# Forget-gate cumulative sum split into two half-sequence row groups and moved into the GLU stage, with its scratch pool relocated and the end of the SSM/gate stage rearranged

A Trainium2 kernel in Tile, reviewed for correctness before it was run.

## The reference

~~~python
import math
import jax, jax.numpy as jnp
from jax import lax
import numpy as np
D_MODEL = 1024
BATCH = 1
SEQ = 1024
DEPTH = 1
CHUNK = 64
N_META = 16
ATTN_HEADS = 8
ATTN_HEAD_DIM = 64
ATTN_WIDTH = ATTN_HEADS * ATTN_HEAD_DIM
Q_BLOCK = 128
SSM_WIDTH = 512
SSM_GROUP = 16
SSM_GROUPS = SSM_WIDTH // SSM_GROUP
SSM_STATE = 64
D_FF = 2816
CONV_WIDTH = 3
RMS_EPS = 1e-6
SPLITS = (ATTN_WIDTH, 2 * ATTN_WIDTH, 3 * ATTN_WIDTH, 3 * ATTN_WIDTH + ATTN_HEADS,
          3 * ATTN_WIDTH + ATTN_HEADS + SSM_WIDTH)
IN_WIDTH = 3 * ATTN_WIDTH + ATTN_HEADS + SSM_WIDTH + 2 * D_MODEL
kernel_name = "hybrid_fox_s5_convffn_meta"
def _rmsnorm(x, g):
    xf = x.astype(jnp.float32)
    y = xf * lax.rsqrt(jnp.mean(xf * xf, axis=-1, keepdims=True) + RMS_EPS)
    return (y * g.astype(jnp.float32)).astype(x.dtype)
def _forgetting_attention(q, k, v, f_logit, b_forget):
    bsz, seq_len, _ = q.shape
    h, dh = ATTN_HEADS, ATTN_HEAD_DIM
    log_f = jax.nn.log_sigmoid(f_logit.astype(jnp.float32) + b_forget.astype(jnp.float32))
    cum_f = jnp.cumsum(log_f, axis=1)
    lp = -(-seq_len // Q_BLOCK) * Q_BLOCK
    pad = lp - seq_len
    q = jnp.pad(q.reshape(bsz, seq_len, h, dh), ((0, 0), (0, pad), (0, 0), (0, 0)))
    k = jnp.pad(k.reshape(bsz, seq_len, h, dh), ((0, 0), (0, pad), (0, 0), (0, 0)))
    v = jnp.pad(v.reshape(bsz, seq_len, h, dh), ((0, 0), (0, pad), (0, 0), (0, 0)))
    cum_f = jnp.pad(cum_f, ((0, 0), (0, pad), (0, 0)))
    nb = lp // Q_BLOCK
    q_blocks = jnp.moveaxis(q.reshape(bsz, nb, Q_BLOCK, h, dh), 1, 0)
    fq_blocks = jnp.moveaxis(cum_f.reshape(bsz, nb, Q_BLOCK, h), 1, 0)
    q_pos = jnp.arange(lp, dtype=jnp.int32).reshape(nb, Q_BLOCK)
    k_pos = jnp.arange(lp, dtype=jnp.int32)
    fk = jnp.transpose(cum_f, (0, 2, 1))[:, :, None, :]
    scale = 1.0 / math.sqrt(dh)
    def block(args):
        qb, fqb, qp = args
        s = jnp.einsum('bqhd,bkhd->bhqk', qb, k, preferred_element_type=jnp.float32) * scale
        s = s + jnp.transpose(fqb, (0, 2, 1))[..., None] - fk
        mask = k_pos[None, :] <= qp[:, None]
        s = jnp.where(mask[None, None], s, -1e30)
        p = jax.nn.softmax(s, axis=-1)
        return jnp.einsum('bhqk,bkhd->bqhd', p.astype(v.dtype), v)
    out = lax.map(block, (q_blocks, fq_blocks, q_pos))
    out = jnp.moveaxis(out, 0, 1).reshape(bsz, lp, ATTN_WIDTH)
    return out[:, :seq_len]
def _s5(u, lam_re, lam_im, b_re, b_im, c_re, c_im, d_skip, log_dt):
    bsz, seq_len, _ = u.shape
    f32 = jnp.float32
    uf = u.astype(f32)
    ug = uf.reshape(bsz, seq_len, SSM_GROUPS, SSM_GROUP)
    lam = lax.complex(lam_re.astype(f32), lam_im.astype(f32))
    dt = jnp.exp(log_dt.astype(f32))[:, None]
    lam_bar = jnp.exp(lam * dt)
    bmat = lax.complex(b_re.astype(f32), b_im.astype(f32))
    cmat = lax.complex(c_re.astype(f32), c_im.astype(f32))
    b_bar = ((lam_bar - 1.0) / lam)[..., None] * bmat
    bu = jnp.einsum('gpc,blgc->lbgp', b_bar, ug.astype(jnp.complex64))
    a = jnp.broadcast_to(lam_bar, (seq_len, 1, SSM_GROUPS, SSM_STATE))
    def combine(e1, e2):
        a1, b1 = e1
        a2, b2 = e2
        return a1 * a2, a2 * b1 + b2
    _, states = lax.associative_scan(combine, (a, bu), axis=0)
    y = jnp.einsum('gcp,lbgp->blgc', cmat, states).real
    return y.reshape(bsz, seq_len, SSM_WIDTH) + d_skip.astype(f32) * uf
def _mixer(xn, w_in, b_forget, w_attn_out, lam_re, lam_im, b_re, b_im, c_re, c_im,
           d_skip, log_dt, w_glu, w_o):
    proj = xn @ w_in
    q, k, v, f_logit, u, gates = jnp.split(proj, SPLITS, axis=-1)
    y_a = _forgetting_attention(q, k, v, f_logit, b_forget) @ w_attn_out
    z = jax.nn.gelu(_s5(u, lam_re, lam_im, b_re, b_im, c_re, c_im, d_skip, log_dt)).astype(xn.dtype)
    zg = z @ w_glu
    y_s = zg[..., :D_MODEL] * jax.nn.sigmoid(zg[..., D_MODEL:])
    g = jax.nn.sigmoid(gates.astype(jnp.float32))
    merged = g[..., :D_MODEL] * y_a.astype(jnp.float32) + g[..., D_MODEL:] * y_s.astype(jnp.float32)
    return merged.astype(xn.dtype) @ w_o
def _conv_ffn(xn, w_up, conv_w, conv_b, w_down):
    seq_len = xn.shape[1]
    hid = xn @ w_up
    hp = jnp.pad(hid, ((0, 0), (CONV_WIDTH - 1, 0), (0, 0)))
    conv = conv_b + sum(hp[:, j:j + seq_len] * conv_w[j] for j in range(CONV_WIDTH))
    val, gate = jnp.split(conv, 2, axis=-1)
    return (jax.nn.silu(gate) * val) @ w_down
def setup_inputs(seed: int = 0) -> dict:
    key = jax.random.key(seed)
    ks = jax.random.split(key, 24)
    f32 = jnp.float32
    n = lambda k, shape, s: jax.random.normal(k, shape, f32) * s
    L = DEPTH
    log_dt = jax.random.uniform(ks[13], (L, SSM_GROUPS), f32, math.log(1e-3), math.log(1e-1))
    lam_im = jnp.broadcast_to(math.pi * jnp.arange(SSM_STATE, dtype=f32), (L, SSM_GROUPS, SSM_STATE))
    return {
        "x": jax.random.normal(ks[0], (BATCH, SEQ, D_MODEL), f32),
        "meta_tokens": n(ks[1], (N_META, D_MODEL), 1.0),
        "norm_mix_g": 1.0 + n(ks[2], (L, D_MODEL), 0.02),
        "w_in": n(ks[3], (L, D_MODEL, IN_WIDTH), D_MODEL ** -0.5),
        "b_forget": 2.0 + n(ks[4], (L, ATTN_HEADS), 0.5),
        "w_attn_out": n(ks[5], (L, ATTN_WIDTH, D_MODEL), ATTN_WIDTH ** -0.5),
        "ssm_lambda_re": -0.5 + n(ks[6], (L, SSM_GROUPS, SSM_STATE), 0.01),
        "ssm_lambda_im": lam_im + n(ks[7], (L, SSM_GROUPS, SSM_STATE), 0.01),
        "ssm_b_re": n(ks[8], (L, SSM_GROUPS, SSM_STATE, SSM_GROUP), (2 * SSM_GROUP) ** -0.5),
        "ssm_b_im": n(ks[9], (L, SSM_GROUPS, SSM_STATE, SSM_GROUP), (2 * SSM_GROUP) ** -0.5),
        "ssm_c_re": n(ks[10], (L, SSM_GROUPS, SSM_GROUP, SSM_STATE), SSM_STATE ** -0.5),
        "ssm_c_im": n(ks[11], (L, SSM_GROUPS, SSM_GROUP, SSM_STATE), SSM_STATE ** -0.5),
        "ssm_d": n(ks[12], (L, SSM_WIDTH), 1.0),
        "ssm_log_dt": log_dt,
        "w_glu": n(ks[14], (L, SSM_WIDTH, 2 * D_MODEL), SSM_WIDTH ** -0.5),
        "w_o": n(ks[15], (L, D_MODEL, D_MODEL), D_MODEL ** -0.5),
        "norm_ffn_g": 1.0 + n(ks[16], (L, D_MODEL), 0.02),
        "w_ffn_up": n(ks[17], (L, D_MODEL, 2 * D_FF), D_MODEL ** -0.5),
        "ffn_conv_w": n(ks[18], (L, CONV_WIDTH, 2 * D_FF), CONV_WIDTH ** -0.5),
        "ffn_conv_b": n(ks[19], (L, 2 * D_FF), 0.01),
        "w_ffn_down": n(ks[20], (L, D_FF, D_MODEL), D_FF ** -0.5),
        "norm_final_g": 1.0 + n(ks[21], (D_MODEL,), 0.02),
    }
def reference(x, meta_tokens, norm_mix_g, w_in, b_forget, w_attn_out, ssm_lambda_re,
              ssm_lambda_im, ssm_b_re, ssm_b_im, ssm_c_re, ssm_c_im, ssm_d, ssm_log_dt,
              w_glu, w_o, norm_ffn_g, w_ffn_up, ffn_conv_w, ffn_conv_b, w_ffn_down,
              norm_final_g):
    bsz = x.shape[0]
    meta = jnp.broadcast_to(meta_tokens.astype(x.dtype)[None], (bsz, N_META, x.shape[-1]))
    h = jnp.concatenate([meta, x], axis=1)
    for layer in range(DEPTH):
        xn = _rmsnorm(h, norm_mix_g[layer])
        h = h + _mixer(xn, w_in[layer], b_forget[layer], w_attn_out[layer],
                       ssm_lambda_re[layer], ssm_lambda_im[layer], ssm_b_re[layer],
                       ssm_b_im[layer], ssm_c_re[layer], ssm_c_im[layer], ssm_d[layer],
                       ssm_log_dt[layer], w_glu[layer], w_o[layer])
        xn = _rmsnorm(h, norm_ffn_g[layer])
        h = h + _conv_ffn(xn, w_ffn_up[layer], ffn_conv_w[layer], ffn_conv_b[layer],
                          w_ffn_down[layer])
    h = _rmsnorm(h, norm_final_g)
    return h[:, N_META:]
_drawn_inputs = setup_inputs
def setup_inputs(seed=0):
    import zlib
    import numpy as np
    out = dict(_drawn_inputs(seed))
    spreads = {}
    factors = {'norm_mix_g': 6.29,
     'ssm_lambda_re': 8.0,
     'ssm_lambda_im': 2.953,
     'ssm_b_re': 4.144,
     'ssm_b_im': 4.179,
     'ssm_c_re': 4.199,
     'ssm_c_im': 4.172,
     'ssm_log_dt': 3.037,
     'norm_ffn_g': 4.012,
     'ffn_conv_b': 8.0,
     'norm_final_g': 2.747}
    for name, (base, spread) in spreads.items():
        noise = np.random.default_rng([zlib.crc32(name.encode()), seed]).standard_normal(out[name].shape)
        drawn = base * np.exp(spread * noise) if base else spread * noise
        out[name] = __import__('jax').numpy.asarray(drawn.astype(out[name].dtype))
    for name, factor in factors.items():
        out[name] = (out[name] * factor).astype(out[name].dtype)
    return out
~~~

## The kernel before

This version passed the check below.

Parts that the change does not touch are left out, as marked.

~~~python
import math
from contextlib import ExitStack
import concourse.bass as bass
import concourse.tile as tile
from concourse import mybir
from concourse.masks import make_identity
from concourse._compat import with_exitstack
F = mybir.dt.float32
R = mybir.dt.float32r
I32 = mybir.dt.int32
BF = mybir.dt.bfloat16
AF = mybir.ActivationFunctionType
ALU = mybir.AluOpType
AX = mybir.AxisListType
PSUM = bass.MemoryType.PSUM
DRAM = bass.MemoryType.DRAM
P = 128
D = 1024
KD = D // P
META = 16
SEQ = 1024
L = META + SEQ
H = 8
DH = 64
AW = H * DH
SW = 512
G = 32
GC = 16
NS = 64
DFF = 2816
NFF = DFF // P
EPS = 1e-6
T0 = META - 2
LQ = L - T0
CH = 8
NCH = L // CH
GQ = G // 4
BLK = [(0, 272), (272, 384), (656, 384)]
UBLK = [(0, 272), (272, 256), (528, 256), (784, 256)]
UN = UBLK[0][1]
QBLK = [(0, 342), (342, 342), (684, 342)]
TILES = [(0, META)] + [(META + P * i, P) for i in range(SEQ // P)]
class ByTag:
    def __init__(self, rest, **tags):
        self.rest, self.tags = rest, tags
    def tile(self, shape, dtype, tag, **k):
        return self.tags.get(tag, self.rest).tile(shape, dtype, tag=tag, **k)
@with_exitstack
def block_kernel(ctx, tc, x, meta, xbt, x0t, g1t, w_q, w_k, w_v, w_f, w_u, w_g, b_f, w_ao, lam_d, bw_d, cw_d,
                 d_sk, l_dt, w_glu, w_o, g2, w_up, cwt_d, w_dn, gf, out, dbg=None, upto=99):
    nc = tc.nc
    dbg = dbg or {}
    out = out[0]
    V, S, GP, PE, SY = nc.vector, nc.scalar, nc.gpsimd, nc.tensor, nc.sync
    def pool(stack, name, bufs=1, side=None, **k):
        return stack.enter_context(
            tc.tile_pool(name=name, bufs=bufs, side=side, reuse_waits="tile", **k))
    cp = pool(ctx, "const", side="left")
    st_w = ExitStack()
    wp = pool(st_w, "wstream", bufs=2, side="right")
    pp = pool(ctx, "psum", space=PSUM)
    dp = pool(ctx, "dram", space=DRAM)
    mm_n = [0, True]
    def mm_ps():
# ... lines 65 to 67 left out
        return pp.tile([P, 512], F, tag="mm", name="mm", bufs=3)
    def po_ps():
        return pp.tile([P, 512], F, tag="po", name="po", bufs=1)
    def s_ps(name="sp"):
        return pp.tile([P, 512], F, tag="sp", name=name, bufs=2)
# ... lines 73 to 76 left out
    def t_ps(name="tp"):
        return pp.tile([P, 512], F, tag="tp", name=name, bufs=2)
    ident = cp.tile([P, P], F, name="ident")
    make_identity(nc, ident)
    nhalf = cp.tile([P, 1], F, name="nhalf")
    V.memset(nhalf, -0.5)
    one = cp.tile([P, 1], F, name="one")
    V.memset(one, 1.0)
    u_d = dp.tile([SW // P, P, P // GC, NCH], F, name="u_d")
    y_d = dp.tile([SW // P, P, P // GC, NCH], F, name="y_d")
    g_d = dp.tile([2 * D, LQ], F, name="g_d")
    m_d = dp.tile([D, LQ], F, name="m_d")
    f_d = dp.tile([H, L], F, name="f_d")
    o_d = dp.tile([AW, L], F, name="o_d")
    h_d = dp.tile([SEQ, D], F, name="h_d")
    a_d = dp.tile([DFF, SEQ], F, name="a_d")
    to_d = {p: dp.tile([D // 2, 512], F, name=f"to_d{p}") for p in (1, 2, 3, 5)}
    t_d = {p: dp.tile([DFF // 2, 512], F, name=f"t_d{p}") for p in (1, 2, 3, 5)}
    def stack(pl, t, n):
        s_ = pl.tile([P, KD, 64], R, tag="stk", name="stk")
# ... lines 97 to 104 left out
    def after(inst, first):
        tc.add_manual_dep(inst.ins, first.ins.name, mybir.DependencyInfo(
# ... lines 107 to 109 left out
    late, n_act = [], [0]
    def lo_by_dma(lo, hi, src):
        S.activation(lo, hi.bitcast(F), AF.Copy, scale=-1.0)
        GP.dma_start(lo, src.bitcast(R), accum_op=ALU.add)
    def wchunk(src, k, eng=None, act=False, copy=False):
        raw = wp.tile([P, k, P], F, tag="raw", name="raw", padded_shape=[P, KD, P])
        ld = (GP if act else SY).dma_start(raw, src)
        if act:
            after(ld, late[0])
        hi = wp.tile([P, k, P], R, tag="whi", name="whi", padded_shape=[P, KD, P])
        lo = wp.tile([P, k, P], R, tag="wlo", name="wlo", padded_shape=[P, KD, P])
        if act:
            cast = S.copy(hi, raw)
            if n_act[0]:
                after(cast, late[1])
            n_act[0] += 1
            lo_by_dma(lo, hi, src)
            return hi, lo
        if copy:
            S.copy(hi, raw)
            split_lo(V, lo, raw, hi)
            return hi, lo
        GP.tensor_scalar(hi, raw, 1.0, 0.0, ALU.mult, ALU.add)
        split_lo(eng or V, lo, raw, hi)
        return hi, lo
    def dense_steps(ps, whi, wlo, ahi, alo, k):
        for i in range(k):
# ... lines 137 to 139 left out
    def dense(*a):
        run(dense_steps(*a))
    def run(gen):
        for _ in gen:
            pass
    def norm_factor(pl, src, n, bufs=10, sq=None, behind=None):
        if sq is None:
            sq = pl.tile([P, D], BF, tag="sq", name="sq")
        ss = pl.tile([P, 1], F, tag="ss", name="ss", bufs=3)
        sa = S.activation(sq[:n], src, AF.Square, accum_out=ss[:n])
        if behind is not None:
            after(sa, behind)
        va = pl.tile([P, 1], F, tag="vr", name="vr", bufs=3)
        V.tensor_scalar(va[:n], ss[:n], 1.0 / D, EPS, ALU.mult, ALU.add)
        rs = pl.tile([P, 1], F, tag="rs", name="rs", bufs=bufs)
# ... lines 155 to 170 left out
    def m_ps():
        return pp.tile([P, 512], F, tag="mm", name="mm", bufs=3)
    def seven(pl, A, B, kh, pieces, shift, top, bot):
        A11, S3, S2, S1, A12, A22, S4 = A
        B11, T3, T2, T1, B21, T4, B22 = B
        wide = max(n for _, n in pieces)
        st = []
        for p0, n in pieces:
            c1, u2, u3 = (pl.tile([P, wide], F, tag=tag, name=tag, bufs=2)[:, :n] for tag in ("c1", "u2", "u3"))
            st.append(dict(p0=p0, n=n, c1=c1, u2=u2, u3=u3, l=slice(p0, p0 + n),
                           r=slice(shift + p0, shift + p0 + n)))
        def prod(q, key, bank, a, b):
            joins = bank is None
            if not joins:
                q[key] = bank()[:, :q["n"]]
            ps, sl = q[key], slice(q["p0"], q["p0"] + q["n"])
            for i in range(kh):
                bh, bl = (t_[:, i, sl] for t_ in b)
                PE.matmul(ps, a[0][:, i], bh, start=(i == 0 and not joins), stop=False, skip_group_check=True)
                PE.matmul(ps, a[0][:, i], bl, start=False, stop=False, skip_group_check=True)
# ... lines 191 to 231 left out
    def rot():
        turn[0] += 1
        return (t_ps, s_ps, t_ps, s_ps, po_ps)[turn[0] % 5]()
    xp = pool(ctx, "feat", side="left")
    xhi = xp.tile([P, KD, L], R, name="xhi")
    xlo = xp.tile([P, KD, L], R, name="xlo")
    st_s = ExitStack()
    sa, sb, sc, sio = (pool(st_s, "ssm" + n, side="left") for n in ("a", "b", "c", "io"))
    sp = ByTag(sb, Gm=sa, Tm=sa, **{tag: sc for tag in ("wr", "wi", "ta", "tb", "dt8", "pd")})
    for tag, n, cols in (("Gm", 2, 1152), ("Tm", 2, L), ("Wi", 2, 1024), ("pc", 1, 2080), ("tq", 3, 1152)):
        sp.tile([P, cols], F, tag=tag, name="hold", bufs=n)
    st_n = ExitStack()
    n1 = pool(st_n, "norm1", side="left")
    uraw = [wp.tile([P, 2, SW], F, tag="raw", name="uraw") for _ in range(2)]
    uraw += [sp.tile([P, 2, SW], F, tag="Tm", name="uraw", bufs=2) for _ in range(2)]
    uh = [wp.tile([P, 2, SW], R, tag=tag, name="uh") for tag in ("whi", "wlo") for _ in range(2)]
    xm = sp.tile([META, D], F, tag="tq", name="xm", bufs=3)
    xT = {0: [sp.tile([P, 4, UN], F, tag="tq", name="xa", bufs=3) for _ in range(2)]}
    g1T = n1.tile([P, KD], F, name="g1T")
    S.dma_start(g1T, g1t)
    GP.dma_start(xm, meta)
    ssm_log, ssm_outs, ssm_loads, ssm_steps = ssm(tc, after, sp, sio, st_ps, ident, u_d, y_d, lam_d, bw_d, cw_d, d_sk, l_dt)
    queue = []
    def load(dst, src):
        queue.append(SY.dma_start(dst, src))
        if len(queue) > 1:
            after(*queue[:-3:-1])
    FIRST = [(0, 1), (1, 1), (2, 1), (3, 1), (4, 2), (6, 2)]
    for k, n in FIRST:
        load(xT[0][k // 4][:, k % 4:k % 4 + n], x0t[:, k:k + n])
        load(uraw[k // 2][:, k % 2:k % 2 + n], w_u[:, k:k + n])
    def load_block(b, tag):
        xT[b] = [sp.tile([P, 4, UBLK[b][1]], F, tag=tag, name="xT", bufs=2) for _ in range(2)]
# ... lines 265 to 267 left out
    def load_x(i):
        tag, bufs = ("Gm", 2) if i in (5, 6) else ("sy", 3)
        place[i] = (sp if i in (5, 6) else sio).tile([P, D], F, tag=tag, name="xt", bufs=bufs)
        load(place[i], x[P * (i - 1):P * i])
    load_block(1, "Wi")
    for i in range(5, 9):
        load_x(i)
    us2, ul2 = (sp.tile([P, 2, n, SW if n == 2 else NCH], dt, tag=tag, name=nm, bufs=1)
                for n, dt, tag, nm in ((CH, F, "pd", "usb"), (2, R, "pc", "ul")))
    ul = [sio.tile([P, 2, SW], R, tag="U", name="ul", bufs=2) for _ in range(2)] + [ul2[:, i] for i in range(2)]
    st_u = ExitStack()
    up = pool(st_u, "uproj", side="left")
    us = [up.tile([P, CH, NCH], F, tag="usb", name="usb", bufs=2) for _ in range(2)]
    us += [us2[:, i] for i in range(2)]
# ... lines 282 to 289 left out
    TB = [(0, 1, 2), (3, 4), (5, 6), (7, 8)]
    spread = {}
    rbs = sp.tile([P, 3, P], F, tag="dt8", name="rb", bufs=1)
    rs01 = sp.tile([P, UN + UBLK[1][1]], F, tag="wr", name="rsB", bufs=2)
    spread[0], spread[1] = rs01[:, :UN], rs01[:, UN:]
    for b in (2, 3):
        spread[b] = sp.tile([P, UBLK[b][1]], F, tag="wi", name="rsB", bufs=2)
    def factors(b):
        tp = t_ps()
        t0, n_ = UBLK[b]
        for i in TB[b]:
            t, n = TILES[i]
            rs = norm_factor(n1, place[i][:n], n, behind=head[0])
            rb = rbs[:n, i % 3]
            V.tensor_copy(rb, rs[:n].broadcast_to([n, P]))
            PE.transpose(tp[:, t - t0:t - t0 + n], rb, ident[:n, :n])
        S.copy(spread[b], tp[:, :n_])
# ... lines 307 to 313 left out
    def normed_features(b):
        t, n = UBLK[b]
        for q in range(2):
            V.tensor_tensor(xT[b][q], xT[b][q], spread[b].unsqueeze(1).broadcast_to([P, 4, n]), ALU.mult)
        return [features(b, k) for k in range(KD)][-1]
    def u_product(b, m):
# ... lines 320 to 327 left out
    for k0, n in FIRST:
        j, sl = k0 // 2, slice(k0 % 2, k0 % 2 + n)
        for k in range(k0, k0 + n):
            features(0, k)
        cp_ = S.copy(uh[j][:, sl], uraw[j][:, sl])
        split_lo(V, ul[j][:, sl], uraw[j][:, sl], uh[j][:, sl])
        for m in range(4):
            for k in range(k0, k0 + n):
                part(first[m], m, k, 0, UN)
    head.append(cp_)
    load_block(2, "Tm")
    load_block(3, "Gm")
    for i in range(1, 5):
        load_x(i)
# ... lines 342 to 351 left out
    for b in (2, 3):
        last = normed_features(b)[1]
        if b == 2:
            gate0 = [(sio if tag == "sy" else sp).tile([P, KD, P], dt, tag=tag, name="g0", bufs=n)
                     for dt, tag, n in ((F, "Tm", 2), (R, "sy", 3), (R, "Tm", 2))]
            GP.dma_start(gate0[0], w_g[KD])
            S.copy(gate0[1], gate0[0])
            lo_by_dma(gate0[2], gate0[1], w_g[KD])
        else:
            late.append(last)
        if b == 3:
            for q in (0, 1):
                factors(q)
            for q in (0, 1):
                cp_, last = normed_features(q)
            late.append(cp_)
        for m in range(4):
            ps = u_product(b, m)
            S.copy(us_part(b, m), by_chunks(ps[:, :UBLK[b][1]]))
    for m in range(4):
        ub = us[m][:, :, :rs01.shape[1] // CH]
        after(V.tensor_tensor(ub, ub, by_chunks(rs01), ALU.mult), last)
    for m in range(4):
        um = u_d[m].rearrange("(j c) g n -> g c j n", c=GC)
        for g in range(P // GC):
            (GP if m % 2 else SY).dma_start(um[g], us[m][GC * g:GC * g + GC])
    for ld in ssm_loads():
        after(ld, queue[-1])
    next(ssm_steps)
    after(ssm_log[n_log], ready)
    ssm_in, ssm_out, ssm_chain = next(ssm_steps)
    chains = {}
    def begin(q):
        ssm_in(q)
        chains[q] = ssm_chain(q)
        next(chains[q])
    st_u.close()
    st_n.close()
    st_f = ExitStack()
    fp = pool(st_f, "fgate", side="right")
    fraw = fp.tile([P, KD, H], F, name="fraw")
    wf = fp.tile([P, KD, 64], R, name="wf")
    bf = fp.tile([H, 1], F, name="bf")
    GP.memset(wf.bitcast(F), 0.0)
    for ld in (GP.dma_start(fraw, w_f), GP.dma_start(bf, b_f.unsqueeze(1))):
        after(ld, late[0])
    GP.tensor_scalar(wf[:, :, :H], fraw, 1.0, 0.0, ALU.mult, ALU.add)
    split_lo(GP, wf[:, :, 32:32 + H], fraw, wf[:, :, :H])
    g0s = sio.tile([P, L], F, tag="sy", name="g0s", bufs=3)
    st_g = ExitStack()
    gp_ = pool(st_g, "gates", side="right")
    okeep = {}
    def gate_chunk(i, pl, tanh):
        whi, wlo = gate0[1:] if i == KD else wchunk(w_g[i], KD, GP, act=not tanh)
        if tanh:
            gs = pl.tile([P, LQ], F, tag="gs", name="gs", bufs=1)
        for t, n in QBLK[::-1] if i == KD else QBLK:
# ... lines 409 to 413 left out
            else:
                if i == KD:
                    gs = g0s[:, t:t + n]
                else:
                    gs = pl.tile([P, LQ // 3], F, tag="gs", name="gs", bufs=2)
# ... lines 419 to 429 left out
    BEHIND = (288, 360, 480, 576)
    gates = stage_gates()
    n_gate = [0]
    def advance(q):
        while n_gate[0] < BEHIND[q]:
            next(gates)
            n_gate[0] += 1
    def forget():
        for t, n in BLK:
            ps = mm_ps()
            for i in range(KD):
                PE.matmul(ps[:64, :n], wf[:, i, :], xhi[:, i, t:t + n], start=(i == 0), stop=False)
                PE.matmul(ps[:64, :n], wf[:, i, :], xlo[:, i, t:t + n], start=False, stop=(i == KD - 1))
            S.copy(fx[:, t:t + n], ps[32:32 + H, :n])
            V.scalar_tensor_tensor(out=fl_[:, t:t + n], in0=ps[:H, :n], scalar=bf, in1=fx[:, t:t + n],
                                   op0=ALU.add, op1=ALU.add)
        V.scalar_tensor_tensor(out=fx, in0=fl_, scalar=-1.0, in1=fl_, op0=ALU.mult, op1=ALU.max)
        S.activation(fx, fx, AF.Exp, scale=-1.0)
        S.activation(fx, fx, AF.Ln, bias=one[:H])
        V.scalar_tensor_tensor(out=fx, in0=fl_, scalar=0.0, in1=fx, op0=ALU.min, op1=ALU.subtract)
        V.tensor_tensor_scan(fl_, one[:H].broadcast_to([H, L]), fx, 0.0, ALU.mult, ALU.add)
        GP.tensor_scalar(fx, fl_, -8.0, 0.0, ALU.mult, ALU.add)
        GP.dma_start(f_d, fx)
        if "f_d" in dbg:
            SY.dma_start(dbg["f_d"], fx)
    st_x = ExitStack()
    sx = pool(st_x, "ssmx", side="left")
    begin(0)
    n_log = len(ssm_log)
    ssm_out(0)
    after(ssm_log[n_log], last)
    begin(1)
    for q in range(4):
        next(chains[q])
        if q < 3:
            ssm_out(q + 1, sx if q == 1 else None)
        advance(q)
        run(chains[q])
        if q < 2:
            begin(q + 2)
        if q == 1:
            next(ssm_steps)
    fl_ = sio.tile([P, L], F, tag="sy", name="fl_", bufs=3)[:H]
    fx = sx.tile([P, 1152], F, tag="Gm", name="fx", bufs=1)[:H, :L]
    run(gates)
    forget()
    st_x.close()
    st_g.close()
    st_s.close()
    st_f.close()
    st_k = ExitStack()
    qps = [pool(st_k, "qkA", side="left")]
    def qk_tiles(pr):
        return {n: qps[pr % 2].tile([P, L], R, tag=n, name=n) for n in ("q0", "q1", "k0", "k1", "kl")}
    def project_qk(pr, t_):
        for w in range(2):
            whi, wlo = wchunk((w_q, w_k)[w][pr], KD, GP, act=pr == 0)
            for t, n in BLK:
                ps = mm_ps()
                yield from dense_steps(ps[:, :n], whi, wlo, xhi[:, :, t:t + n], xlo[:, :, t:t + n], KD)
                s_ = slice(t, t + n)
                p0, p1 = ps[:64, :n], ps[64:, :n]
                if w == 0:
# ... lines 493 to 496 left out
                else:
# ... lines 498 to 502 left out
                    split_lo(V, t_["kl"][64:, s_], p1, t_["k1"][64:, s_])
    st_z, st_k2 = ExitStack(), ExitStack()
    gz = {n: pool(st_k2, "gated" + n, side="left") for n in ("ms", "gl", "cg")}
    zqa, zqb, zqc = (pool(st_z, "z" + n, side="left") for n in "abc")
    TH = L // 2
    NC2 = NCH // 2
    zs = [[pl.tile([P, 2, L], R, name=f"z{w}{r}") for w in "hl"] for r, pl in enumerate((zqa, zqc))]
    T3, T2, T1 = ([zqb.tile([P, 2, TH], R, name=f"z{i}{w}") for w in "hl"] for i in (3, 2, 1))
    zp = pool(st_z, "glu", side="left")
    def zblock(r, h_):
        return [t_[:, :, TH * h_:TH * h_ + TH] for t_ in zs[r]]
    def fold(t_):
        return t_.rearrange("p (n j) -> p j n", j=CH)
    def load_z():
        zts = []
        for m in range(4):
            tag = "gl" if m % 2 else "ms"
            zt = gz[tag].tile([P, CH, NCH], F, tag=tag, name="zt", bufs=2)
            ym = y_d[m].rearrange("(j c) g n -> g c j n", c=GC)
# ... lines 522 to 524 left out
        def split_z(m):
            w_ = NC2 if m < 2 else NCH
            zh, zl = (fold(t_[:, m % 2, :CH * w_]) for t_ in zs[m // 2])
            after(S.copy(zh, zts[m][:, :, :w_]), ssm_outs[4])
            after(split_lo(V, zl, zts[m][:, :, :w_], zh), ssm_log[-1])
        split_z(0)
        split_z(1)
# ... lines 532 to 534 left out
        for k in range(2):
            fa, fb = (gz["cg"].tile([P, L], F, tag="cg", name="zf", bufs=2) for _ in range(2))
            f1, f2, f3, f4 = (fold(f_[:, TH * q:TH * q + TH]) for f_ in (fa, fb) for q in range(2))
            after(V.tensor_tensor(f1, part(0, 1, k), part(0, 0, k), ALU.subtract), ssm_log[-1])
            after(GP.tensor_tensor(f3, part(1, 1, k), part(0, 1, k), ALU.subtract), ssm_outs[7])
            V.tensor_tensor(f2, part(1, 1, k), f1, ALU.subtract)
            V.tensor_tensor(f4, part(1, 0, k), f2, ALU.subtract)
            for f_, t_ in zip((fa, fa, fb, fb), (T1, T2, T3, T4)):
                q = 0 if t_ is T1 or t_ is T3 else TH
                hi, lo = t_[0][:, k], t_[1][:, k]
                after(S.copy(hi, f_[:, q:q + TH]), ssm_outs[6])
                split_lo(V, lo, f_[:, q:q + TH], hi)
            split_z(2 + k)
        return T4
    def glu(i):
        gs = gz["gl"].tile([P, LQ], F, tag="gl", name="gl", bufs=2, padded_shape=[P, L])
        SY.dma_start(gs, g_d[D + P * i:D + P * i + P])
        raw = wp.tile([P, KD, P], F, tag="raw", name="raw")
# ... lines 553 to 560 left out
        def combine(a, b, op):
            f_ = zp.tile([P, 2, P], F, tag="sf", name="sf", bufs=2)
            GP.tensor_tensor(f_, a, b, op)
            return f_
        A = weight_forms(raw[:, 0:2], raw[:, 2:4], raw[:, 4:6], raw[:, 6:8], combine, split_q)
        ms = gz["ms"].tile([P, L], F, tag="ms", name="ms", bufs=2)
        cg = gz["cg"].tile([P, L], F, tag="cg", name="cg", bufs=2)
        seven(zp, A, [zblock(0, 0), T3, T2, T1, zblock(1, 0), T4, zblock(1, 1)], 2,
              [(0, TH // 2), (TH // 2, TH // 2)], TH, ms, cg)
        return i, gs, ms[:, T0:], cg[:, T0:]
    def gate(i, gs, ms, cg, behind=None):
        for q in range(3):
            sl = slice(342 * q, 342 * q + 342)
            sg = S.activation(cg[:, sl], cg[:, sl], AF.Sigmoid)
            if behind is not None:
                after(sg, behind)
            GP.tensor_tensor(cg[:, sl], cg[:, sl], gs[:, sl], ALU.mult)
            V.tensor_tensor(ms[:, sl], ms[:, sl], cg[:, sl], ALU.mult)
        SY.dma_start(m_d[P * i:P * i + P], ms)
    n_used = [0]
    T4 = load_z()
    qk = qk_tiles(0)
    run(project_qk(0, qk))
    slots = []
    for q in range(4):
        t_ = wp.tile([P, 2, 2, 2, P], R, tag="wlo" if q % 2 else "whi", name="ops")
        slots += [t_[:, 0], t_[:, 1]]
    t_ = zp.tile([P, 2, 2, 2, P], R, name="ops")
    slots += [t_[:, 0], t_[:, 1]]
    for i in range(KD - 1):
        gate(*glu(i))
    last_glu = glu(KD - 1)
    st_z.close()
    st_v = ExitStack()
    vp = pool(st_v, "vals", side="right")
    vt = vp.tile([P, len(TILES), H, P], R, name="vt")
    GP.memset(vt[:, 0].bitcast(F), 0.0)
    st_wv = ExitStack()
    wvp = pool(st_wv, "wv", side="left")
    wvh = wvp.tile([P, KD, AW], R, name="wvh")
    wvl = wvp.tile([P, KD, AW], R, name="wvl")
    def value_weights(q):
        if q < 2:
            raw = wp.tile([P, 2, AW], F, tag="raw", name="raw")
        else:
            t_ = "gl" if q == 2 else "cg"
            raw = gz[t_].tile([P, L], F, tag=t_, name="raw", bufs=2)
            raw = raw[:, :2 * AW].rearrange("p (k m) -> p k m", k=2)
        SY.dma_start(raw, w_v[:, 2 * q:2 * q + 2])
        sl = slice(2 * q, 2 * q + 2)
        cp_ = S.copy(wvh[:, sl], raw)
        split_lo(V, wvl[:, sl], raw, wvh[:, sl])
        return cp_
    def values():
# ... lines 615 to 620 left out
        for c, (t, n) in [*enumerate(TILES)][1:] + [(0, TILES[0])]:
            ps = ahead.get(c) or mm_ps()
            o = ps[:n]
            if c == 0:
                stacked(ps, vstk, wvh, wvl)
                mv = wvp.tile([META, AW], F, name="mv")
# ... lines 627 to 637 left out
    firsts = [value_weights(q) for q in range(4)]
    gate(*last_glu, behind=firsts[3])
    vstk = stack(wvp, 0, META)
    values()
    st_wv.close()
    st_k2.close()
    if "m_d" in dbg:
        SY.dma_start(dbg["m_d"], m_d)
    st_a = ExitStack()
    qps.append(pool(st_k, "qkB", side="left"))
    ap = pool(st_a, "attn", side="left")
    KS = [META + P * c for c in range(len(TILES))]
    qzero = [[ap.tile([P, P], R, name=f"qz{e}{j}") for j in range(2)] for e in range(2)]
# ... lines 651 to 653 left out
    def scores(t_, e, c, fb):
        t, n = TILES[c]
        kc = KS[c]
        Qs, Ks = t_[f"q{e}"], t_[f"k{e}"]
        hr = slice(64 * e, 64 * e + 64)
        m_ = max(n, 32)
        dg = kc - n
        qz = qzero[e][c % 2]
        GP.tensor_copy(qz[hr, :m_], Qs[hr, t:t + m_].bitcast(F))
        fm = ap.tile([P, P], F, tag="fm", name="fm", bufs=2)
        GP.affine_select(out=fm[:n, :n], in_=fb[:n, dg:kc], pattern=[[-1, n]],
                         compare_op=ALU.is_ge, fill=-1e30, base=0, channel_multiplier=1)
        pt = ap.tile([P, L], F, tag="pt", name="pt", bufs=4)
        mx = ap.tile([P, 4], F, tag="mx", name="mx", bufs=4)
# ... lines 668 to 670 left out
        for b in range(nb):
            a0, a1 = b * w, min(kc, b * w + w)
            ps = s_ps()
            PE.matmul(ps[:m_, :a1 - a0], Qs[:, t:t + m_], Ks[:, a0:a1], start=True, stop=False)
            PE.matmul(ps[:m_, :a1 - a0], qz[:, :m_], t_["kl"][:, a0:a1], start=False, stop=True)
            for lo, hi, src in ((a0, min(a1, dg), fb), (max(a0, dg), a1, None)):
                if hi <= lo:
                    continue
                s_ = fb[:n, lo:hi] if src is not None else fm[:n, lo - dg:hi - dg]
                V.tensor_tensor_reduce(out=pt[:n, lo:hi], in0=ps[:n, lo - a0:hi - a0], in1=s_, scale=1.0,
                                       scalar=-3e38, op0=ALU.add, op1=ALU.max, accum_out=mx[:n, ns:ns + 1])
                ns += 1
        nm = ap.tile([P, 4], F, tag="nm", name="nm", bufs=4)
        if ns > 1:
            V.reduce_max(nm[:n, 0:1], mx[:n, :ns], axis=AX.X)
        V.tensor_scalar(nm[:n, 1:2], nm[:n, 0:1] if ns > 1 else mx[:n, :1], -0.125, None, ALU.mult)
        S.activation(pt[:n, :kc], pt[:n, :kc], AF.Exp, bias=nm[:n, 1:2], scale=0.125, accum_out=nm[:n, 2:3])
        V.reciprocal(nm[:n, 3:4], nm[:n, 2:3])
        GP.tensor_scalar(pt[:n, :kc], pt[:n, :kc], nm[:n, 3:4], 1.0, ALU.mult, ALU.mult)
        return pt
    def pv(h, cs, pts, ob):
# ... lines 692 to 700 left out
        def turn(grp):
# ... lines 702 to 713 left out
            th = ap.tile([P, 512], R, tag="th", name="th", bufs=2)
            tl = ap.tile([P, 512], R, tag="tl", name="tl", bufs=2)
# ... lines 716 to 722 left out
        for g_, grp in enumerate(groups):
# ... lines 724 to 729 left out
            for gi, kk in enumerate(order(grp)):
                last = kk == order(groups[-1])[-1]
                PE.matmul(po[:, :w], vt[:kn, kk, h, :], th[:kn, gi * w:gi * w + w], start=(kk == 0), stop=False)
                mk = PE.matmul(po[:, :w], vt[:kn, kk, h, :], tl[:kn, gi * w:gi * w + w], start=False, stop=last)
            marks.append(mk)
        ot = ap.tile([64, 256], F, tag="ot", name="ot", bufs=1)
        S.copy(ot[:, :w], po[64:, :w])
        V.tensor_tensor(ob[64 * e:64 * e + 64, :w], po[:64, :w], ot[:, :w], ALU.add)
    GA = [2, 1, 1, 3]
    SLACK = 5
    QKN = 2 * len(BLK) * 3 * KD
    GAN = len(QBLK) * 3 * KD
    HOOKS = 2 * sum(1 + (c + 1) // 2 for c in range(1, len(TILES), 2))
    stream = iter(())
    left = [0, 0]
    marks = []
    def fill():
        k = -(-left[0] // max(1, left[1]))
        left[1] -= 1
        anchor = marks[-SLACK] if len(marks) >= SLACK else None
        for _ in range(k):
            if left[0] > 0:
                left[0] -= 1
                mm = next(stream, None)
                if mm is not None and anchor is not None:
                    tc.add_manual_dep(mm.ins, anchor.ins.name, mybir.DependencyInfo(
# ... lines 756 to 762 left out
    def out_weight_sums(i, first):
# ... lines 764 to 766 left out
        for p, src, more in steps[i] if i < len(steps) else ():
            d_ = GP.dma_start(to_d[p], src, accum_op=ALU.add) if more else SY.dma_start(to_d[p], src)
            after(d_, first)
    units = [((0,), e) for e in range(2)] + [((c, c + 1), e) for c in range(1, len(TILES), 2) for e in range(2)]
    mm_n[1] = False
    done = 0
    for pr in range(H // 2):
        fbs = []
        for e in range(2):
            fb = ap.tile([P, L], F, tag="fb", name="fb", bufs=2)
            SY.dma_start(fb, f_d[2 * pr + e].partition_broadcast(P))
            fbs.append(fb)
        gens, cnt = [], 0
        last_pair = pr == H // 2 - 1
        if not last_pair:
            qk_next = qk_tiles(pr + 1)
            gens.append(project_qk(pr + 1, qk_next))
            cnt += QKN
        for i in range(done, done + GA[pr]):
            gens.append(gate_chunk(i, ap, True))
            cnt += GAN
        done += GA[pr]
        stream = chain_(*gens)
        left[:] = [cnt, HOOKS]
        if pr == 0:
            for _ in range(24):
                next(stream)
                left[0] -= 1
        obs = {}
        def second(cs, e, pts):
            if e == 0:
                obs[cs] = ap.tile([P, 256], F, tag="ob", name="ob", bufs=1)
# ... lines 799 to 823 left out
        second(*prev)
        run(stream)
        if pr < H // 2 - 1:
            qk = qk_next
    st_a.close()
    st_v.close()
    if "o_d" in dbg:
        SY.dma_start(dbg["o_d"], o_d)
    mm_n[1] = True
    st_o = ExitStack()
    mp = pool(st_o, "merged", side="right")
    merged = [mp.tile([P, LQ], F, tag=f"mr{i}", name=f"mr{i}") for i in range(KD)]
    st_m = ExitStack()
    mg = pool(st_m, "mergein", side="left")
    for m in (1, 2):
        of = merged[KD - m]
        S.dma_start(of, o_d[P * m:P * m + P, T0:])
        okeep[m] = mg.tile([P, LQ], R, name=f"ohi{m}"), mg.tile([P, LQ], R, name=f"olo{m}")
# ... lines 842 to 844 left out
    def side_loads(i):
        ga = None
        if i < KD - 1:
            ga = mg.tile([P, LQ], F, tag="ga", name="ga", bufs=2)
            SY.dma_start(ga, g_d[P * i:P * i + P])
        ld = SY.dma_start(merged[i], m_d[P * i:P * i + P])
        if i > 2:
            after(ld, added[i - 3])
        return ga
    def flat(t_):
        return t_.rearrange("p k n -> p (k n)")
    MINUS = (1, 2, 3, 6)
    JOINS = {4: 0, 5: 1, 6: 3}
# ... lines 858 to 862 left out
    def out_weights(p, q, pl, tag, bufs=2):
        t_ = pl.tile([P, 2, 512], F, tag=tag, name="wr", bufs=bufs)
        src = (o_block(*own_w[p]) if p in own_w else to_d[p])[256 * q:256 * q + 256]
        ld = SY.dma_start(t_, src.rearrange("(c p) d -> p c d", p=P))
        if p == 4:
            after(ld, added[2 + 2 * q])
        for i in range(2):
            wr[p, 2 * q + i] = t_[:, i], src[P * i:P * i + P]
# ... lines 871 to 892 left out
    for mm in gate_chunk(KD - 1, mg, True):
        tc.add_manual_dep(mm.ins, marks[-1].ins.name, mybir.DependencyInfo(
            mybir.DependencyClass.NoSync, mybir.DependencyReason.DATA), reason="reserve")
    os_ = [(m, *(o[:, -LQ:] for o in okeep[m])) for m in (0, 3, 1, 2)]
    for i in range(KD):
# ... lines 898 to 911 left out
        out_forms((0, 4)[i // 4], i % 4)
    st_m.close()
    st_k.close()
    st_2 = ExitStack()
    n2 = pool(st_2, "norm2", side="left")
    g2B = n2.tile([P, D], F, name="g2B")
    u2t = [n2.tile([P, 2, 512], F, tag="xs", name="u2", bufs=2) for _ in range(2)]
    u2 = [t_[:, i] for t_ in u2t for i in range(2)]
    hm = n2.tile([2, D], F, name="hm")
    mstk = n2.tile([P, 12, 64], R, name="mstk")
    md = n2.tile([P, 12, 2], F, name="md")
    ml = n2.tile([2, 512], F, name="ml")
    h2 = n2.tile([P, KD, D], F, name="h2")
    SY.dma_start(hm, meta[T0:])
    SY.dma_start(g2B, g2.partition_broadcast(P))
    st_sm = ExitStack()
    sm_ = pool(st_sm, "smallops", side="left")
    small = [sm_.tile([P, 4, 512], R, name=f"op{q}") for q in range(4)]
# ... lines 930 to 936 left out
    HALF = [slice(0, 512), slice(512, D)]
    def meta_product(ps, q, p, start=True, stop=True):
        for i, (_, _, bh, bl) in enumerate(slots_of[p]):
            PE.matmul(ps[:64], mstk[:, 4 * q + i], bh, start=start and i == 0, stop=False, skip_group_check=True)
            PE.matmul(ps[:64], mstk[:, 4 * q + i], bl, start=False, stop=stop and i == 3, skip_group_check=True)
    def meta_out(ps, cols):
        S.copy(ml, ps[32:34])
        V.tensor_tensor(ml, ml, ps[:2], ALU.add)
        GP.tensor_tensor(hm[:, cols], hm[:, cols], ml, ALU.add)
    SETS = ((m_ps, m_ps, m_ps, po_ps), (s_ps, t_ps, s_ps, t_ps))
# ... lines 947 to 967 left out
    def normed(c, dst, n):
        if c:
            pl, tag, bufs = (rp, "raw", 3) if c in (7, 2) else (n2, "xs", 2)
            xs = pl.tile([P, D], F, tag=tag, name="xs", bufs=bufs)
        else:
            xs = dst
        sq = rp.tile([P, D], BF, tag="sf", name="sq", bufs=2)
# ... lines 975 to 979 left out
    def up_raw(m):
        raw = rp.tile([P, KD, P], F, tag="raw", name="raw", bufs=3)
        SY.dma_start(raw, w_up[m])
        return raw
    def ring():
        t_ = rp.tile([P, 2, KH, P], R, tag="sw", name="sw", bufs=8)
# ... lines 986 to 997 left out
    def conv_out(m, tag):
        if m % NFF == NFF - 1:
            return ha.tile([P, SEQ], F, tag="h", name=tag, bufs=3, padded_shape=[P, 2 * NH])
        return ha.tile([P, SEQ], F, tag=tag, name=tag)
# ... lines 1002 to 1039 left out
    KH = KD // 2
# ... lines 1041 to 1043 left out
    for p in (0, 4, 1, 5, 2, 3, 6):
        if p == 2:
# ... lines 1046 to 1048 left out
            cwt = fc.tile([P, 4, 2 * NFF], F, name="cwt")
# ... lines 1050 to 1076 left out
    for tag in ("og", "ov"):
        ha.tile([P, SEQ], F, tag=tag, name=tag)
# ... lines 1079 to 1086 left out
    NH = LQ // 2 + 1
    HS = LQ - NH
    PIECES = [(0, 258), (258, 256)]
    st_t = ExitStack()
    tq = pool(st_t, "tforms", side="left")
    T = [[tq.tile([P, KH, NH], R, name=f"t{i}{w}") for w in "hl"] for i in range(4)]
    sums = []
    def combine(a, b, op):
        f_ = rp.tile([P, KH, P], F, tag="sf", name="sf", bufs=2)
# ... lines 1096 to 1116 left out
    def xn_forms():
# ... lines 1118 to 1120 left out
        for k in range(KH):
            fa = ha.tile([P, 2 * NH], F, tag="h", name="fa", bufs=3)
            fb = ha.tile([P, 2 * NH], F, tag="h", name="fb", bufs=3)
            token_forms(k, whole, (fa[:, :NH], fa[:, NH:], fb[:, :NH], fb[:, NH:]),
                        [[t_[:, k] for t_ in pr_] for pr_ in T])
    def block_pair(c):
        rg, rv = up_raw(NFF + c), up_raw(c)
        n_ = len(sums)
        A = weight_forms(rg[:, :KH], rg[:, KH:], rv[:, :KH], rv[:, KH:], combine, split_q)
        down_weight_sums(c - 3, sums[n_])
        hg = ha.tile([P, LQ], F, tag="h", name="hg", bufs=3, padded_shape=[P, 2 * NH])
        hv = ha.tile([P, LQ], F, tag="h", name="hv", bufs=3, padded_shape=[P, 2 * NH])
# ... lines 1133 to 1151 left out
    small = [down1.tile([P, 4, 512], R, name=f"op{q}") for q in range(4)]
# ... lines 1153 to 1157 left out
    def raw_tile(j, k, h_):
        if (k, h_) not in pairs.setdefault(j, {}):
            pairs[j][k, h_] = dpool[j % 4 // 2].tile([P, 512], F, tag=f"a{k}{h_}", name="ar", bufs=2)
        return pairs[j][k, h_]
    def behind(ld, j):
        if h_load and j in groups[1]:
            after(ld, h_load[-1])
# ... lines 1165 to 1170 left out
    def forms(p, j):
        r = pairs[j]
        b_ = down1.tile([P, 512], F, tag="w", name="wr", bufs=8)
# ... lines 1174 to 1204 left out
    def square(c, cols):
        s_ = dn.tile([P, 1], F, tag="ss", name="ss", bufs=4)
        S.activation(sq[:, :cols.stop - cols.start], hs[c][:, cols], AF.Square, accum_out=s_)
        va = dn.tile([P, 1], F, tag="va", name="va", bufs=12)
        V.scalar_tensor_tensor(out=va, in0=s_, scalar=1.0 / D, in1=ss[c] if c in ss else eps, op0=ALU.mult, op1=ALU.add)
        ss[c] = va
    def finish(c, a, b):
        rs = dn.tile([P, 1], F, tag="rs", name="rs", bufs=2)
# ... lines 1213 to 1216 left out
        S.dma_start(out[P * c:P * c + P, a], hs[c][:, a])
    def product(g, p, slots, first, last):
        l_, r_ = HALF
        joins = p in JOINS
# ... lines 1221 to 1266 left out
    ORDER = (0, 4, 1, 2, 5, 3, 6)
# ... lines 1268 to 1288 left out
    gfB = dn.tile([P, D], F, name="gfB")
    raw_tile(2, 0, 0)
    sq = dn.tile([P, 512], BF, name="sq")
    eps = dn.tile([P, 1], F, name="eps")
    V.memset(eps, EPS)
    hs = [dn.tile([P, D], F, name=f"hs{c}") for c in range(4)]
    u2 = [dn.tile([P, 512], F, name=f"u2{c}") for c in range(4)]
    hs += [dn.tile([P, D], F, name=f"hs{c}") for c in range(4, KD)]
    small2 = [dn.tile([P, 4, 512], R, name=f"op{q}") for q in range(4, 6)]
# ... lines 1298 to 1307 left out
def ssm(tc, after, sp, sio, s_ps, ident, u_d, y_d, lam_d, bw_d, cw_d, d_sk, l_dt):
    nc = tc.nc
    V, S, GP, PE, SY = nc.vector, nc.scalar, nc.gpsimd, nc.tensor, nc.sync
# ... lines 1311 to 1319 left out
    def big(tag, shape, name=None):
        return (sio if tag in ("sy", "U") else sp).tile(shape, F, tag=tag, name=name or tag, bufs=bufs[tag])
    def sm(shape, name=None, dt=F):
        n_small[0] += 1
        nm = name or f"sm{n_small[0]}"
        return sp.tile(shape, dt, name=nm, tag=nm)
# ... lines 1326 to 1334 left out
    def rest():
# ... lines 1336 to 1437 left out
        NP_ = G // 2
        NLG = NCH.bit_length()
# ... lines 1440 to 1448 left out
        NH = NP_ // 2
# ... lines 1450 to 1476 left out
        SH = [P, G, GC]
# ... lines 1478 to 1485 left out
        HQ = GQ // 2
# ... lines 1487 to 1494 left out
        def output_tables(qt, pl=None):
            g0, bcx, bcp = views(qt)
            Gm = pl.tile([P, GQ, CH + 1, GC], F, tag="Gm", name="Gm", bufs=1) if pl else big("Gm", [P, GQ, CH + 1, GC])
# ... lines 1498 to 1532 left out
        def chain(qt):
            Wi, = state[qt]
            U = big("U", [P, GQ, NCH])
# ... lines 1536 to 1574 left out
            Y = big("sy", [P, GQ, NCH], "Y")
# ... lines 1576 to 1590 left out
_OUTS = [((1, SEQ, D), "float32")]
# ... lines 1592 to 1615 left out
def kernel(**inputs):
# ... lines 1617 to 1623 left out
    for name, a in _laid_out(**inputs).items():
        a = _np.ascontiguousarray(a)
        arrays[f"in_{name}_dram"] = a
        args.append(nc.dram_tensor(f"in_{name}_dram", a.shape, _mybir.dt.from_np(a.dtype), kind="ExternalInput").ap())
    for i, (shape, dtype) in enumerate(_OUTS):
        dt = _mybir.dt.from_np(_np.dtype(dtype))
        args.append(nc.dram_tensor(f"out_{i}_dram", shape, dt, kind="ExternalOutput").ap())
# ... lines 1631 to 1635 left out
~~~

## The change

The forget-gate path folds the 1040 positions into two halves of 520, held on partitions 0–7 and 32–39, so that the elementwise work and the scan run over half as many columns. `forget()` now only produces the logits. `forget_sum()` does log-sigmoid, scan, carry and store later, behind the first GLU gate, so that this work no longer holds up the end of the SSM stage. The scratch tile moves to a right-side pool that outlives the SSM pools, and `bf` is loaded twice so that both row groups have their bias.

~~~diff
--- before.py
+++ after.py
@@ -237,9 +237,9 @@
     xlo = xp.tile([P, KD, L], R, name="xlo")
     st_s = ExitStack()
     sa, sb, sc, sio = (pool(st_s, "ssm" + n, side="left") for n in ("a", "b", "c", "io"))
     sp = ByTag(sb, Gm=sa, Tm=sa, **{tag: sc for tag in ("wr", "wi", "ta", "tb", "dt8", "pd")})
-    for tag, n, cols in (("Gm", 2, 1152), ("Tm", 2, L), ("Wi", 2, 1024), ("pc", 1, 2080), ("tq", 3, 1152)):
+    for tag, n, cols in (("Gm", 2, 1152), ("Tm", 2, 1024), ("Wi", 2, 1024), ("pc", 1, 2080), ("tq", 3, 1152)):
         sp.tile([P, cols], F, tag=tag, name="hold", bufs=n)
     st_n = ExitStack()
     n1 = pool(st_n, "norm1", side="left")
     uraw = [wp.tile([P, 2, SW], F, tag="raw", name="uraw") for _ in range(2)]
@@ -386,15 +386,17 @@
         chains[q] = ssm_chain(q)
         next(chains[q])
     st_u.close()
     st_n.close()
+    st_x = ExitStack()
+    sx = pool(st_x, "ssmx", side="right")
     st_f = ExitStack()
     fp = pool(st_f, "fgate", side="right")
     fraw = fp.tile([P, KD, H], F, name="fraw")
     wf = fp.tile([P, KD, 64], R, name="wf")
-    bf = fp.tile([H, 1], F, name="bf")
+    bf = fp.tile([64, 1], F, name="bf")
     GP.memset(wf.bitcast(F), 0.0)
-    for ld in (GP.dma_start(fraw, w_f), GP.dma_start(bf, b_f.unsqueeze(1))):
+    for ld in (GP.dma_start(fraw, w_f), *(GP.dma_start(bf[r:r + H], b_f.unsqueeze(1)) for r in (0, 32))):
         after(ld, late[0])
     GP.tensor_scalar(wf[:, :, :H], fraw, 1.0, 0.0, ALU.mult, ALU.add)
     split_lo(GP, wf[:, :, 32:32 + H], fraw, wf[:, :, :H])
     g0s = sio.tile([P, L], F, tag="sy", name="g0s", bufs=3)
@@ -433,28 +435,37 @@
     def advance(q):
         while n_gate[0] < BEHIND[q]:
             next(gates)
             n_gate[0] += 1
+    HL = L // 2
+    FR = 32 + H
     def forget():
+        w = sx.tile([P, 1152], F, tag="Gm", name="fg", bufs=1)
+        fl_, fx, ct = w[:FR, :HL], w[:FR, HL:L], w[:FR, L:L + 1]
+        GP.memset(w[:FR], 0.0)
         for t, n in BLK:
             ps = mm_ps()
             for i in range(KD):
                 PE.matmul(ps[:64, :n], wf[:, i, :], xhi[:, i, t:t + n], start=(i == 0), stop=False)
                 PE.matmul(ps[:64, :n], wf[:, i, :], xlo[:, i, t:t + n], start=False, stop=(i == KD - 1))
-            S.copy(fx[:, t:t + n], ps[32:32 + H, :n])
-            V.scalar_tensor_tensor(out=fl_[:, t:t + n], in0=ps[:H, :n], scalar=bf, in1=fx[:, t:t + n],
-                                   op0=ALU.add, op1=ALU.add)
-        V.scalar_tensor_tensor(out=fx, in0=fl_, scalar=-1.0, in1=fl_, op0=ALU.mult, op1=ALU.max)
+            for r, a in ((0, 0), (32, HL)):
+                lo, up_ = max(t, a), min(t + n, a + HL)
+                if lo < up_:
+                    sl, ri = slice(lo - a, up_ - a), slice(r, r + H)
+                    S.copy(fx[ri, sl], ps[32 - r:32 - r + H, lo - t:up_ - t])
+                    V.scalar_tensor_tensor(out=fl_[ri, sl], in0=ps[ri, lo - t:up_ - t], scalar=bf[ri], in1=fx[ri, sl],
+                                           op0=ALU.add, op1=ALU.add)
+        return fl_, fx, ct
+    def forget_sum(fl_, fx, ct, behind):
+        after(V.scalar_tensor_tensor(out=fx, in0=fl_, scalar=-1.0, in1=fl_, op0=ALU.mult, op1=ALU.max), behind)
         S.activation(fx, fx, AF.Exp, scale=-1.0)
-        S.activation(fx, fx, AF.Ln, bias=one[:H])
+        S.activation(fx, fx, AF.Ln, bias=one[:FR])
         V.scalar_tensor_tensor(out=fx, in0=fl_, scalar=0.0, in1=fx, op0=ALU.min, op1=ALU.subtract)
-        V.tensor_tensor_scan(fl_, one[:H].broadcast_to([H, L]), fx, 0.0, ALU.mult, ALU.add)
-        GP.tensor_scalar(fx, fl_, -8.0, 0.0, ALU.mult, ALU.add)
-        GP.dma_start(f_d, fx)
-        if "f_d" in dbg:
-            SY.dma_start(dbg["f_d"], fx)
-    st_x = ExitStack()
-    sx = pool(st_x, "ssmx", side="left")
+        V.tensor_tensor_scan(fl_, one[:FR].broadcast_to([FR, HL]), fx, 0.0, ALU.mult, ALU.add)
+        S.copy(ct[32:], fl_[:H, HL - 1:])
+        V.tensor_scalar(fx, fl_, ct, -8.0, ALU.add, ALU.mult)
+        for r, a in ((0, 0), (32, HL)):
+            GP.dma_start(f_d[:, a:a + HL], fx[r:r + H])
     begin(0)
     n_log = len(ssm_log)
     ssm_out(0)
     after(ssm_log[n_log], last)
@@ -468,16 +479,12 @@
         if q < 2:
             begin(q + 2)
         if q == 1:
             next(ssm_steps)
-    fl_ = sio.tile([P, L], F, tag="sy", name="fl_", bufs=3)[:H]
-    fx = sx.tile([P, 1152], F, tag="Gm", name="fx", bufs=1)[:H, :L]
-    run(gates)
-    forget()
-    st_x.close()
+    f_rows = forget()
     st_g.close()
+    st_f.close()
     st_s.close()
-    st_f.close()
     st_k = ExitStack()
     qps = [pool(st_k, "qkA", side="left")]
     def qk_tiles(pr):
         return {n: qps[pr % 2].tile([P, L], R, tag=n, name=n) for n in ("q0", "q1", "k0", "k1", "kl")}
@@ -574,10 +581,11 @@
             sg = S.activation(cg[:, sl], cg[:, sl], AF.Sigmoid)
             if behind is not None:
                 after(sg, behind)
             GP.tensor_tensor(cg[:, sl], cg[:, sl], gs[:, sl], ALU.mult)
-            V.tensor_tensor(ms[:, sl], ms[:, sl], cg[:, sl], ALU.mult)
+            last = V.tensor_tensor(ms[:, sl], ms[:, sl], cg[:, sl], ALU.mult)
         SY.dma_start(m_d[P * i:P * i + P], ms)
+        return last
     n_used = [0]
     T4 = load_z()
     qk = qk_tiles(0)
     run(project_qk(0, qk))
@@ -587,11 +595,14 @@
         slots += [t_[:, 0], t_[:, 1]]
     t_ = zp.tile([P, 2, 2, 2, P], R, name="ops")
     slots += [t_[:, 0], t_[:, 1]]
     for i in range(KD - 1):
-        gate(*glu(i))
+        done = gate(*glu(i))
+        if i == 0:
+            forget_sum(*f_rows, done)
     last_glu = glu(KD - 1)
     st_z.close()
+    st_x.close()
     st_v = ExitStack()
     vp = pool(st_v, "vals", side="right")
     vt = vp.tile([P, len(TILES), H, P], R, name="vt")
     GP.memset(vt[:, 0].bitcast(F), 0.0)
~~~

## The check

The check is the build for the chip, then a run in the instruction-level simulator with its race detector on. The run must end, and the outputs must be finite and agree with the reference within bounds. The ways it can end:

A. it passes
B. a data race: two accesses to the same memory (SBUF, PSUM or DRAM) that nothing orders, a PSUM bank conflict among them
C. a semaphore race: a wait that different increments can meet, or an increment or clear that is not ordered with a wait and can change what the wait sees
D. deadlock or hang: instructions wait on each other for ever, whether the build finds the cycle, the simulator stops, or the run times out
E. NaN or inf turns up in an output or on the way
F. wrong values: finite, but they differ from the reference by more than the check allows
G. a read of memory that was never written or still holds another tile's data, or an access out of bounds
H. the build refuses the kernel: no space, an operand or instruction that the hardware rules do not allow, or a check of the builder such as low-precision accumulation
I. the chip stops the program with an error

## The review, before the run

**Gate stream (`g_d`), the place that deserves the least trust.** The old tail ran `run(gates)` before `forget()`. The new tail goes from the loop straight to `f_rows = forget()`, and nothing else resumes `gates`.

- `advance(q)` calls `next(gates)` until `BEHIND[q]`, which ends at 576.
- A chunk yields `GAN = len(QBLK) * 3 * KD` = 3·3·8 = 72 times, once per matmul. Callers use the yielded value as `mm.ins`.
- The attention stage covers chunks 0–6 (`GA` sums to 7) and `gate_chunk(KD - 1, mg, True)` covers chunk 7. That leaves chunks 8–15 for `stage_gates`, and 8·72 = 576.
- After the 576th `next`, the generator is suspended at the yield of its last matmul. In `gate_chunk` the choice of `gs`, the evacuation and the store follow the matmuls of a block.
- The other stops (288, 360, 480) are also multiples of 24. There the pending evacuation is emitted by the next `advance`. After q=3 only `run(gates)` did that.

If chunks run in order, the last block is `QBLK[2]` = (684, 342) of chunk 15, so `g_d[1920:2048, 684:1026]` is never stored. `glu(7)` loads all of it with `SY.dma_start(gs, g_d[D + P * i:D + P * i + P])`. `gate` then multiplies it into `cg` and `ms` and stores `m_d`.

In the simulator never-written DRAM would hold NaN.

**Split indices, safe.**
- Block (0,272) gives only r=0, 0–272.
- Block (272,384) gives r=0, 272–520 and r=32, 520–656.
- Block (656,384) gives only r=32, 656–1040.
- Each half receives exactly 520 columns.
- `ps[32 - r:32 - r + H]` picks the other weight half. Copies start at partition 0 or 32.
- The `scalar_tensor_tensor` has one PSUM tensor, and `fx`, `bf` and the output start on the same partition.

**Uninitialised rows, safe.** `GP.memset(w[:FR], 0.0)` covers rows 8–31, so Exp, Ln and the scan over 40 partitions stay finite. `bf` is loaded at 0–7 and 32–39, and only those rows are read.

**Carry, safe.** `ct[0:32]` is zero. `ct[32:]` receives the total of the first half from `fl_[:H, HL - 1:]`. `(fl_ + ct) * -8` matches the old scale. The two DMAs fill all of `f_d`, which attention reads later through Tile's dependencies.

**Scratch lifetime, safe.** `fg` reuses the one `Gm` slot of `sx` after the SSM table is released. The tile is 1152 columns and 1041 are used. `sx` closes after `forget_sum` and before `vp` opens on the right. The right-hand order wp, sx, fp, gates closes as a stack.

**SBUF space, tight.** With `T4` most likely in the unused `zblock(0, 1)`, the GLU stage counts about 208,100 bytes per partition. Adding 4,608 for `sx` gives about 212,700, against about 212,800 usable (the Trainium skill's SBUF page gives about 208 KiB). It fits by my visible count, but hidden tags could break it.

**`Tm` hold cut to 1024, probably safe.** The visible `Tm` tiles (`uraw`, `xT[2]`, `gate0`) are 1024 columns. A slot takes the maximum size of its tag.

**Ordering, safe.** `after(..., behind)` places a Vector instruction behind an earlier Vector instruction, which adds no cycle. Tile orders the PSUM readers by bank. The name `done` is reset to 0 before attention uses it, and `last` is local to `gate`.

A never-stored block should first show as a NaN in the simulator. It could instead be reported as a read of unwritten memory, or give wrong values if that DRAM happened to be finite.

A 13%, B 2%, C 1%, D 3%, E 41%, G 25%, F 8%, H 6%, I 1%.

Forecast: E.

## The result

The version produced NaN or inf.

~~~text
NonfiniteError: g_d_77 has 43776 nan elements, 33.33333333333333%
~~~

## The repair

A later version passed the same check. Against the failing version:

~~~diff
--- before.py
+++ after.py
@@ -474,18 +474,19 @@
         next(chains[q])
         if q < 3:
             ssm_out(q + 1, sx if q == 1 else None)
         advance(q)
         run(chains[q])
         if q < 2:
             begin(q + 2)
         if q == 1:
             next(ssm_steps)
+    run(gates)
     f_rows = forget()
     st_g.close()
     st_f.close()
     st_s.close()
     st_k = ExitStack()
     qps = [pool(st_k, "qkA", side="left")]
     def qk_tiles(pr):
         return {n: qps[pr % 2].tile([P, L], R, tag=n, name=n) for n in ("q0", "q1", "k0", "k1", "kl")}
     def project_qk(pr, t_):
~~~

## Why

**The fault.** The change removes `run(gates)` after the SSM loop and puts nothing in its place. The tail becomes `f_rows = forget()`, followed by the pool closes. From there `gates` is never resumed.

`gates` is a Python generator. `advance(q)` steps it with `next(gates)` until `n_gate[0]` reaches `BEHIND[q]`, and the last entry of `BEHIND = (288, 360, 480, 576)` is 576. Callers use what gate chunks yield as a matmul (`mm.ins`), and `GAN = len(QBLK) * 3 * KD` puts 3·3·8 = 72 steps in a chunk, 24 in each column block.

Later code takes chunks 0 to 6 (`GA = [2, 1, 1, 3]`) and chunk 7 (`gate_chunk(KD - 1, mg, True)`). The early stage therefore owns chunks 8 to 15: 8·72 = 576 steps.

The 576th `next` stops the generator at the yield of its last matmul. Code after that yield, the evacuation and store of the block into `g_d`, is emitted only if the generator is resumed. At 288, 360 and 480 (12, 15 and 20 blocks of 24) the next `advance` resumes it. After q = 3 only `run(gates)` did.

**The message.** One block of one chunk is 128 rows by 342 columns, or 43776 elements. A whole chunk, as read by `SY.dma_start(gs, g_d[D + P * i:D + P * i + P])`, is 128·1026 = 131328 elements, and 43776 is exactly one third of it. The tool reports those two figures: `g_d_77 has 43776 nan elements, 33.33333333333333%`. The percentage fits a read of one chunk and not all of `g_d`, which has 2048 rows.

The simulator fills memory that was never written with NaN. Tile orders a read behind the writes that exist, so here the one store into `g_d` that was never emitted causes no wait and no complaint from the build.

**The repair.** Its only line puts `run(gates)` back between the loop and `forget()`. The generator is driven to its end, so the last block is evacuated and stored. It also runs before `st_g.close()`, which closes the pool named "gates". This is a cure: the missing data is now produced, and the repaired version passed the same check, output comparison included.

**What has nothing to do with it.** The repair leaves the rest of the change as it was: the `Tm` hold of 1024 columns, `sx` on the right side, the double load of `bf`, the two-half row groups, `forget_sum`, its carry, and its place behind the first `gate`. The passing run covers all of them.

**Not settled.** The bodies of `stage_gates` and most of `gate_chunk` are left out, so the order of the chunks is not visible. If they run in order, the missing block is `g_d[1920:2048, 684:1026]`. If chunk `KD` came last, `QBLK[::-1]` would make it the first 342 columns of that chunk. The message gives the size of the hole, not its rows.

## On a chip

It would do harm on a chip too: one 128 by 342 block of `g_d` would never be stored, and `gate` would multiply whatever that DRAM held into `ms` and store it in `m_d`, so part of the merged activations would be wrong. This rests on the code; what unwritten DRAM holds on a chip is not shown, so the result there might be finite and wrong where the simulator gives NaN.

## The review in hindsight

The review named both the cause and the letter. The deciding step was to ask who still resumes the generator: "nothing else resumes `gates`". It joined this to the count 8·72 = 576 and to the remark that after the last `next` the generator "is suspended at the yield of its last matmul". It also explained why the earlier stops do no harm, which closes the natural objection that stopping at a multiple of 24 already worked three times. The predicted hole of 128 by 342 matches the tool's 43776 elements.

The exact rows and columns, and `glu(7)` as the reader, were given under the condition "If chunks run in order". The run does not confirm that condition.

One small weakness lies elsewhere. The SBUF totals of "about 208,100" and "about 212,700" bytes are stated without the items that add up to them, so a reader cannot check them. The repaired version, with the same pools, did build.

## What to carry to other kernels

When instructions are emitted by stepping a Python generator a counted number of times, remember that the code after the last yield runs only if something resumes it. A count equal to the number of yields leaves whatever stands after the last yield unemitted, here the final evacuation and store. When a change removes or moves a drain such as `run(gates)`, list every remaining resumer and what stands after the last yield. Ordering derived from recorded accesses cannot reveal a write that was never issued, so also check that each buffer region read later has a writer.
